# A change to a kernel

A Trainium2 kernel in raw Bass. Each change is traced through the code before it is run; then its result is given, and at the end why.

## The inputs

From the reference program:

~~~python
D_MODEL = 1024
BATCH = 1
SEQ = 256
DEPTH = 1
HEAD_DIM = 64
N_HEADS_MOBA = 8
N_HEADS_SB = 8
D_MOBA = N_HEADS_MOBA * HEAD_DIM
D_SB = N_HEADS_SB * HEAD_DIM
MOBA_BLOCK = 256
MOBA_TOP_K = 3
Q_CHUNK = 128
ROPE_THETA = 500000.0
ROPE_DIM = HEAD_DIM // 4
D_FF = 2816
FFN_RES = 0.5
EPS = 1e-6
D_IN = 3 * D_MOBA + 3 * D_SB + 2 * D_MODEL
NEG = -1e30
N_HEADS_FOX = 8
N_HEADS_DSA = 8
N_IDX_HEADS = 8
IDX_DIM = 64
TOPK_MAX = 256
Q_BLOCK = 128
N_BUCKETS = 32
MAX_DISTANCE = 128
NEG_INF = -1e30
FOX_W = N_HEADS_FOX * HEAD_DIM
DSA_W = N_HEADS_DSA * HEAD_DIM
IDX_Q_W = N_IDX_HEADS * IDX_DIM
IN_SPLITS = (FOX_W, FOX_W, FOX_W, N_HEADS_FOX,
             DSA_W, HEAD_DIM, HEAD_DIM,
             IDX_Q_W, IDX_DIM, N_IDX_HEADS,
             D_MODEL, D_MODEL)
IN_WIDTH = 3 * FOX_W + N_HEADS_FOX + DSA_W + 2 * HEAD_DIM + IDX_Q_W + IDX_DIM + N_IDX_HEADS + 2 * D_MODEL
_drawn_inputs = setup_inputs
def setup_inputs(seed=0):
    out = dict(first_inputs(seed))
    for name, value in second_inputs(seed + 1).items():
        if name != "x":
            out[name + "_2"] = value
    return out
def setup_inputs(seed=0):
    import zlib
    import numpy as np
    out = dict(_drawn_inputs(seed))
    spreads = {}
    factors = {'b_gate': 8.0,
     'ffn1_norm_2': 4.404,
     'mix_norm_2': 3.404,
     'b_forget_2': 41.151,
     'fox_q_norm_2': 8.0,
     'fox_k_norm_2': 8.0,
     'dsa_q_norm_2': 8.0,
     'dsa_k_norm_2': 8.0,
     'ffn2_norm_2': 7.235,
     'rel_bias_2': 3.108}
    for name, (base, spread) in spreads.items():
        noise = np.random.default_rng([zlib.crc32(name.encode()), seed]).standard_normal(out[name].shape)
        drawn = base * np.exp(spread * noise) if base else spread * noise
        out[name] = __import__('jax').numpy.asarray(drawn.astype(out[name].dtype))
    for name, factor in factors.items():
        out[name] = (out[name] * factor).astype(out[name].dtype)
    return out
~~~

## The kernel

This version passes the check below. Parts that the changes do not touch are left out, as marked.

~~~python
from contextlib import ExitStack
import concourse.bass as bass
from concourse import mybir
F32 = mybir.dt.float32
F32R = mybir.dt.float32r
I32 = mybir.dt.int32
ALU = mybir.AluOpType
ACT = mybir.ActivationFunctionType
AX_X = mybir.AxisListType.X
P = 128
SEQ = 256
DM = 1024
FF = 2816
HD = 64
NH = 8
HW = NH * HD
KC = DM // P
TT = SEQ // P
NB = 512
CH = 256
NCH = FF // CH
# ... lines 22 to 24 left out
SC = 384
# ... lines 26 to 42 left out
FIRST_OF = {"F0": 0, "F2": 1}
PAIRS = {"F0": 0, "F1": 2 * NCH - 2, "F2": 4 * NCH - 2, "F3": 6 * NCH - 4}
FFN_OF = {"F0": 0, "F1": 1, "F2": 2, "F3": 3}
# ... lines 46 to 64 left out
def items_of(b):
    if b == 0:
        out = [(10, "TR", ("qa", 0)), (11, "TR", ("ka", 0)), (12, "TR", ("qa", 1)), (14, "TR", ("ka", 1))]
        out += [(t, "SM", ("moba", h)) for h, t in enumerate((13, 15, 16, 17, 19, 20, 21, 22))]
# ... lines 69 to 75 stand in the diff
        out += [(t, "SM", ("fox", h)) for h, t in enumerate((21, 22, 23, 24, 25, 26, 27, 28))]
        out += [(29, "TR", ("dq", 0)), (30, "TR", ("dq", 1))]
# ... lines 78 to 81 left out
STACKED = ("qa", "kb", "iq", "fq", "dq")
def halves_of(it):
    kind, h = it.what if it.kind != "IX" else ("idx", it.what)
    return {"moba": [("qa", h // 4), ("ka", h // 4)], "sb": [("qb", h // 4), ("kb", h // 4)],
            "fox": [("fq", h // 4), ("fk", h // 4)], "dsa": [("dq", h // 4), ("dk", 0)],
            "idx": [("iq", h // 4), ("ik", 0)]}[kind]
def plan():
# ... lines 89 to 91 left out
    for b in (0, 1):
        for slot, kind, what in items_of(b):
# ... lines 94 to 100 stand in the diff
                it.ix = ix
                ix += 1
            if kind == "TR":
# ... lines 104 to 117 left out
ITEMS, FLAT = plan()
# ... lines 119 to 123 left out
C_ID, C_CAUSAL, C_PAST, C_ONE, C_LE, C_GE, C_ALL = 0, 128, 512, 896, 1024, 1152, 1280
def build(nc, a, out):
    ctx = ExitStack()
    with ctx:
        def sb(name, shape, dt=F32):
            return ctx.enter_context(nc.sbuf_tensor(name, shape, dt))
        def sem(name):
            return ctx.enter_context(nc.semaphore(name))
        banks = ctx.enter_context(nc.psum_tensor("banks", [P, 8, NB], F32))
        bank = [banks[:, i, :] for i in range(8)]
# ... lines 134 to 142 left out
        gain = [sb(f"gain{i}", [P, DM]) for i in range(2)]
        gate = sb("gate", [P, TT, 2 * DM])
        const = sb("const", [P, C_GE])
        small = sb("small", [P, 256])
        hid = ExitStack()
# ... lines 148 to 153 stand in the diff
        v_a = mb("v_a", [P, TT, HW])
        y = [mb("y_a", [P, TT, HW]), mb("y_b", [P, TT, HW])]
# ... lines 156 to 176 left out
        dk_rows = mb("dk_rows", [P, TT, 2 * HD])
        ik_twice, ik_rest = twice[1][:, 0, :], rest[1][:, 0:2, :]
        dv = mb("dv", [P, TT, HD])
        index, work = gate[:, 1, DM:DM + SC], gate[:, 0, DM:DM + SC]
        sel = mb("sel", [P, SC])
        toep = mb("toep", [P, NH, SEQ])
        hg = mb("hg", [P, 4])
# ... lines 184 to 189 stand in the diff
        def cum_bias(h):
            return cum_place(h // 2)[:, SC * (h % 2):SC * (h % 2 + 1)]
# ... lines 192 to 196 left out
        rstd = cols(14)
# ... lines 198 to 204 left out
        lgf = cols(16)
        lgt = cols(16)
# ... lines 207 to 217 left out
        head_squares = gate[:, :, 3 * NB:4 * NB]
        posi = gate[:, 1, 2 * SC:2 * SC + 2].bitcast(I32)
# ... lines 220 to 230 stand in the diff
        tri_ge = gate[:, 1, DM:DM + P]
        lag_rows = gate[0:NH, 1, SC:2 * SC]
# ... lines 233 to 245 left out
        ident_in = sem("ident_in")
# ... lines 247 to 253 left out
        rstd_done = sem("rstd_done")
        silu_done = sem("silu_done")
        h_done = sem("h_done")
# ... lines 257 to 265 stand in the diff
        pair_scaled = sem("pair_scaled")
        pair_silu = sem("pair_silu")
# ... lines 268 to 272 left out
        rows_ready = sem("rows_ready")
# ... lines 274 to 277 left out
        scored = sem("scored")
        read_a = sem("read_a")
# ... lines 280 to 297 left out
        indexed = sem("indexed")
        y_hi = sem("y_hi")
# ... lines 300 to 305 stand in the diff
        tri_in = sem("tri_in")
        tri_done = sem("tri_done")
# ... lines 308 to 311 left out
        mT_hi = sem("mT_hi")
# ... lines 313 to 319 stand in the diff
        b_row_in = [sem("b_row_in0"), sem("b_row_in1")]
# ... lines 321 to 329 left out
        ident = const[:, C_ID:C_ID + P]
        causal = const[:, C_CAUSAL:C_CAUSAL + SC]
        past = const[:, C_PAST:C_PAST + SC]
        ones = const[:, C_ONE:C_ONE + P]
        tri_le = const[:, C_LE:C_LE + P]
# ... lines 335 to 340 stand in the diff
        branch_w = [("w_branch_moba", "w_branch_sb"), ("w_branch_a_2", "w_branch_b_2")]
# ... lines 342 to 346 left out
        GAIN_OF = {"F0": 0, "M0": 1, "F1": 2, "Z": 3, "F2": 4, "M1": 5, "F3": 6}
# ... lines 348 to 359 left out
        def pairs_before(ph, c):
            return PAIRS[ph] + 2 * (c - FIRST[ph])
# ... lines 362 to 430 left out
        def _(sp):
# ... lines 432 to 460 left out
            sp.dma_start(ident, a["consts"][:, 0:P]).then_inc(ident_in, 16)
# ... lines 462 to 497 left out
        def _(pool):
            def zero_rest():
                for odd, r in ((0, slice(HD, P)), (1, slice(0, HD))):
                    for half in range(2):
# ... lines 502 to 507 stand in the diff
            for t in range(TT):
                pool.dma_start(posi[:, t:t + 1], a["positions"][0, t * P:(t + 1) * P]
                               .rearrange("(p o) -> p o", o=1)).then_inc(pos_in, 16)
# ... lines 511 to 527 stand in the diff
                    pool.dma_start(bias_rows, bias_row.rearrange("h (o c) -> h o c", o=1).to_broadcast([NH, P, SC]))\
                        .then_inc(vrow_out, 16)
                    pool.wait_ge(unit_used, BASE["F0"] + FFN_UNITS)
                    zero_rest()
                    pool.dma_start(tri_ge, a["consts"][:, C_GE:]).then_inc(tri_in, 16)
# ... lines 533 to 537 left out
                if m == 5:
                    pool.wait_ge(unit_used, BASE["F2"] + FFN_UNITS)
                    zero_rest()
                    skew = bass.AP(bias_rows.tensor, P - 1, [[SC - 1, P], [P * SC, NH], [1, SEQ]])
                    pool.wait_ge(vrow_out, 32)
                    pool.dma_start(toep[:], skew).then_inc(mix_in, 16)
                    for k, name in enumerate(("fox_q_norm_2", "fox_k_norm_2", "dsa_q_norm_2", "dsa_k_norm_2")):
                        for r in range(2):
# ... lines 546 to 553 stand in the diff
            pool.dma_start(gate[:, :, 0:2 * SC], cum_rows[0:4, :].rearrange("(t h) s -> t (h s)", t=2)
                           .partition_broadcast(P)).then_inc(cum_in, 16)
            for k in (2, 3):
                pool.dma_start(cum_place(k), cum_rows[2 * k:2 * k + 2, :].rearrange("h s -> (h s)")
                               .partition_broadcast(P)).then_inc(cum_in, 16)
            pool.wait_ge(cum_in, 48)
            pool.wait_ge(rows_ready, 5)
            for h in range(NH):
                ends = cum_bias(h).rearrange("p (k s) -> p k s", k=3)[:, 0:3:2, :]
                pool.tensor_tensor(ends, ends,
                                   causal[:, 0:P].rearrange("p (o s) -> p o s", o=1).to_broadcast([P, 2, P]),
                                   ALU.add).then_inc(cum_masked, 1)
            pool.wait_ge(evac_act, 24)
            chain = [0]
            def link(ins):
                chain[0] += 1
                ins.then_inc(pool_chain, 1)
                pool.wait_ge(pool_chain, chain[0])
            pool.wait_ge(rows_ready, 6)
            head_norm(pool, link, xg[:, :, 0:HW], NH).then_inc(dq_ready, 1)
            pool.wait_ge(selected, TT)
            dsa = [it for it in HEADS if it.b == 1 and it.what[0] == "dsa"]
            for h in range(NH):
                if h >= 2:
# ... lines 578 to 583 stand in the diff
            def link(ins):
                chain[0] += 1
                ins.then_inc(act_chain, 1)
                act.wait_ge(act_chain, chain[0])
            def split_hi(u):
# ... lines 589 to 592 left out
                act.activation(w_hi[u % SLOTS][:, 0:n], raw[u % RAWS][:, 0:n], ACT.Copy).then_inc(hi_done, 1)
            def turned_hi(ph, qs):
                for q in qs:
                    tt, n = quarters(ph)[q]
                    act.wait_ge(x_turned, 4 * PREP_OF[ph] + q + 1)
                    act.activation(xT_hi[:, 4 * n:4 * n + 4, tt * P:(tt + 1) * P],
                                   bank[turn_banks(ph)[q]][:].rearrange("p (k t) -> p k t", k=4),
                                   ACT.Copy).then_inc(xT_hi_done, 1)
            def first_x_hi(j):
                act.wait_ge(x_turned, j + 1)
                for i in range(2):
                    k = 2 * j + i
                    ins = act.activation(xT_hi[:, k, :], bank[4 + j][:, i * SEQ:(i + 1) * SEQ], ACT.Copy,
                                         scale=gain_cols[:, k:k + 1])
# ... lines 607 to 624 left out
            def first_silu(ph):
                for tt in range(TT):
# ... lines 627 to 630 left out
                    g = GAIN_OF[ph]
                    act.activation(gsil[tt], bank[tt][:, 0:CH], ACT.Silu,
                                   scale=rstd[:, 2 * g + tt:2 * g + tt + 1]).then_inc(silu_done, 1)
# ... lines 634 to 642 stand in the diff
                    act.wait_ge(pair_done, n // 2 + 1)
                else:
                    act.wait_ge(unit_used, BASE[ph] + 2 * c + 2)
                if c == 1 and p == 0 and ph in FIRST_OF:
                    act.wait_ge(h_done, 2 * FIRST_OF[ph] + 2)
                else:
                    act.wait_ge(pair_summed, n)
                b = pair_banks(c, p)
                act.activation(low_part, banks[:, b:b + 2, SEQ:NB], ACT.Copy).then_inc(low_copied, 1)
# ... lines 652 to 656 left out
            def pair_round(ph, c, p):
                n = pairs_before(ph, c) + p
                act.wait_ge(pair_h, n + 1)
                act.activation(hT_hi[:, 2 * c + p, :], pair_rows[p][:, 0, :], ACT.Copy).then_inc(pair_hi, 1)
            def ffn(ph):
                u0 = BASE[ph]
                if ph == "F0":
                    act.wait_ge(gain_copied, 1)
                    for u in range(2):
# ... lines 666 to 668 left out
                        else:
                            act.wait_ge(first_half[1], 16)
                            act.activation(gate_half(w_hi[1]), gate_half(raw[1]), ACT.Copy).then_inc(first_half_hi[1], 1)
# ... lines 672 to 674 left out
                        act.activation(up_half(w_hi[u]), up_half(raw[u]), ACT.Copy).then_inc(hi_done, 1)
# ... lines 676 to 679 left out
                if ph != "F2":
                    split_hi(u0 + 3)
                if ph in FIRST_OF:
                    act.wait_ge(rstd_done, GAIN_OF[ph] + 1)
                    first_silu(ph)
# ... lines 685 to 691 stand in the diff
                for c in range(FIRST[ph], NCH):
                    low(ph, c, 0)
                    if c > 0:
# ... lines 695 to 701 stand in the diff
                    split_hi(u0 + 5 + 2 * c)
                    pair_round(ph, c, 1)
                    if c < NCH - 1:
                        split_hi(u0 + 6 + 2 * c)
# ... lines 706 to 714 stand in the diff
                        act.activation(cosr, cosr, ACT.Sin).then_inc(sin_done, 1)
            def mixer(b):
                ph = ("M0", "M1")[b]
                g = GAIN_OF[ph]
# ... lines 719 to 724 left out
                def evac(j, tts=(0, 1)):
# ... lines 726 to 729 left out
                    if j == 0:
                        act.wait_ge(rstd_done, g + 1)
                    for tt in tts:
                        src = bank[2 * (j % 2) + tt]
                        wait_chunk(act, ph, j, tt)
                        if b == 0:
                            if j in (2, 5):
                                mv((v_a, v_b)[j // 3][:, tt, :], src[:], True)
                            else:
                                c0 = HW * (j % 3)
# ... lines 740 to 749 left out
                        else:
                            c0 = {0: 0, 2: 0, 3: 512, 5: 0}[j]
                            mv(xg[:, tt, c0:c0 + HW], src[:], True)
                def gate_rows(j):
                    fox = [it for it in HEADS if it.what[0] == "fox"]
                    if j < 8:
                        act.wait_ge(read_d, fox[3].read)
                    for tt in range(TT):
# ... lines 758 to 767 stand in the diff
                    S = bank[4 + it.i % 2]
                    if name == "dk":
                        act.activation(dk_twice[:], S[:, 0:SEQ], ACT.Copy, scale=hg[:, 3:4]).then_inc(qk_hi, 1)
                        return
                    if name == "ik":
                        act.activation(ik_twice, S[:, 0:SEQ], ACT.Copy).then_inc(qk_hi, 1)
                        return
                    scale = scale_of(name)
# ... lines 776 to 784 left out
                def exps(it):
                    act.wait_ge(read_d, it.read)
# ... lines 787 to 794 left out
                def scale_probs(it):
# ... lines 796 to 798 left out
                    act.activation(e[:, P:SC], e[:, P:SC], ACT.Copy, scale=rowinv[:, k + 1:k + 2]).then_inc(scaled_a, 1)
# ... lines 800 to 808 left out
                def guess_heads(k):
# ... lines 810 to 812 left out
                    act.activation(head_guess[:, c], head_guess[:, c], ACT.Exp, scale=-0.5).then_inc(heads_guessed, 1)
                def copy_turned(it):
# ... lines 815 to 817 left out
                    act.activation(probT[it.m % 2][:], head_bank(it)[:, 0:SC], ACT.Copy).then_inc(copied, 1)
# ... lines 819 to 827 left out
                def relu(it):
                    act.wait_ge(scored, it.i + 1)
                    if it.ix >= 2:
                        act.wait_ge(indexed, it.ix - 1)
                    act.activation(soft[it.ix % 2][:], bank[4 + it.i % 2][:, 0:SC], ACT.Relu,
                                   scale=HD ** -0.5).then_inc(read_a, 1)
                def y_round(br, n):
# ... lines 835 to 838 left out
                    else:
                        act.wait_ge(scored, HEADS[15 if b == 0 else 23].i + 1)
                    k = slice(2 * n, 2 * n + 2)
                    act.activation(yT_hi[br][:, k, :], y_cols[br][:, k, :], ACT.Copy).then_inc(y_hi, 1)
                for slot in range(LAST_SLOT):
# ... lines 844 to 855 left out
                    for it in ITEMS[b]:
                        if it.kind == "SM" and it.what[0] == "fox" and slot - it.slot == SM_AT["scale"]:
                            scale_probs(it)
                    for it in ITEMS[b]:
                        if it.kind == "SM" and slot - it.slot == SM_AT["exp"]:
                            exps(it)
                    if b == 1 and slot == 10:
                        act.wait_ge(logf, 1)
# ... lines 864 to 871 stand in the diff
                            turn(it)
# ... lines 873 to 888 left out
                    if b == 0 and slot == 13:
                        act.wait_ge(tri_in, 16)
                        act.activation(tri_r[:, P:2 * P], ones, ACT.Copy)
                        act.activation(tri_r[:, 0:P], tri_ge, ACT.Copy).then_inc(tri_done, 1)
# ... lines 893 to 904 left out
                for q, (tt, n) in enumerate(Q_MIX):
                    act.wait_ge(m_turned, 4 * b + q + 1)
                    act.activation(xT_hi[:, 4 * n:4 * n + 4, tt * P:(tt + 1) * P],
                                   bank[4 + q][:].rearrange("p (k t) -> p k t", k=4), ACT.Copy).then_inc(mT_hi, 1)
# ... lines 909 to 921 left out
        def _(dve):
            chain = [0]
            def link(ins):
                chain[0] += 1
                ins.then_inc(dve_chain, 1)
                dve.wait_ge(dve_chain, chain[0])
# ... lines 928 to 987 left out
            def rms(g):
                dve.wait_ge(squared, 2 * (g + 1))
                rsqrt(dve, link, 0, rstd[:, 2 * g:2 * g + 2], ss[:, 2 * g:2 * g + 2], 2, 1.0 / DM).then_inc(rstd_done, 1)
                dve.wait_ge(rstd_done, g + 1)
            def two_norms():
# ... lines 993 to 1002 left out
                rsqrt(dve, link, 0, rstd[:, 6:10], ss[:, 6:10], 4, 1.0 / DM).then_inc(rstd_done, 1)
                dve.wait_ge(rstd_done, 4)
                dve.tensor_tensor(r4, r4, r3, ALU.mult).then_inc(rstd_done, 1)
                dve.wait_ge(rstd_done, 5)
# ... lines 1007 to 1010 left out
            def first_hidden(ph):
                for tt in range(TT):
                    dve.wait_ge(silu_done, 2 * FIRST_OF[ph] + tt + 1)
                    dve.tensor_tensor(hs[tt], bank[tt][:, CH:2 * CH], gsil[tt], ALU.mult).then_inc(h_done, 1)
            def first_hidden_lo(ph):
# ... lines 1016 to 1028 stand in the diff
                dve.wait_ge(low_copied, n + 1)
                b = pair_banks(c, p)
                dve.tensor_tensor(pair_rows[p], banks[:, b:b + 2, 0:SEQ], low_part, ALU.add).then_inc(pair_summed, 1)
# ... lines 1032 to 1038 stand in the diff
            def pair_hidden(ph, c, p):
                n = pairs_before(ph, c) + p
# ... lines 1041 to 1048 left out
            def ffn(ph):
                u0 = BASE[ph]
                seam(ph)
                split_lo(u0 + 2)
                if ph == "F2":
# ... lines 1054 to 1060 stand in the diff
                    first_hidden(ph)
                    split_lo(u0 + 4)
# ... lines 1063 to 1088 left out
            def angles():
# ... lines 1090 to 1101 left out
                dve.tensor_scalar(cosr, cosr, -1.0, 1.5707963267948966, ALU.mult, ALU.add).then_inc(ang_done, 1)
            def mixer(b):
# ... lines 1104 to 1110 left out
                def rotate():
# ... lines 1112 to 1115 left out
                    for tt in range(TT):
# ... lines 1117 to 1125 left out
                        dve.tensor_tensor(x2, t[2], t[3], ALU.add).then_inc(rows_ready, 1)
# ... lines 1127 to 1140 left out
                def norm_heads(k):
# ... lines 1142 to 1151 left out
                    ins.then_inc(rows_ready, 1)
                def norm_dk():
# ... lines 1154 to 1157 left out
                    dve.tensor_copy(dk_rows[:, :, HD:2 * HD], dk_rows[:, :, 0:HD]).then_inc(rows_ready, 1)
                def narrow():
# ... lines 1160 to 1162 left out
                    for tt in range(TT):
                        ins = dve.tensor_tensor(lgf[:, 8 * tt:8 * tt + 8], lgf[:, 8 * tt:8 * tt + 8], bfor, ALU.add)
                    link(ins)
                    dve.scalar_tensor_tensor(lgt, lgf, -1.0, lgf, ALU.mult, ALU.max).then_inc(logf, 1)
                    dve.tensor_scalar(hg[:, 0:1], hg[:, 0:1], HD ** -0.5, None, ALU.mult)
                    link(dve.tensor_scalar(hg[:, 2:3], hg[:, 2:3], HD ** -0.5, None, ALU.mult))
# ... lines 1169 to 1174 stand in the diff
                        if tt == 0:
                            dve.wait_ge(b_row_in[j % 2], 16 * ((j - 6) // 2 + 1))
                        dve.scalar_tensor_tensor(gate[:, tt, (j - 6) * NB:(j - 5) * NB], bank[2 * (j % 2) + tt][:],
                                                 rstd[:, 2 * g + tt:2 * g + tt + 1], b_row[j % 2][:],
                                                 ALU.mult, ALU.add).then_inc(evac_dve, 1)
                def soften(it):
                    dve.wait_ge(scored, it.i + 1)
                    if it.softs >= 2:
                        dve.wait_ge(exped, it.softs - 1)
                    S, s = bank[4 + it.i % 2], score[it.m % 2]
# ... lines 1185 to 1207 left out
                def sb_clamp(it):
                    dve.wait_ge(scored, it.i + 1)
# ... lines 1210 to 1214 left out
                    dve.tensor_tensor(s[:], bank[4 + it.i % 2][:, 0:SC], past, ALU.add).then_inc(read_d, 1)
                    dve.wait_ge(read_d, it.read)
# ... lines 1217 to 1231 left out
                def accumulate(it):
                    h = it.what
                    dve.wait_ge(read_a, it.read)
# ... lines 1235 to 1252 left out
                def select(tt):
# ... lines 1254 to 1264 left out
                    dve.tensor_tensor(sel[:, c], sel[:, c], causal[:, c], ALU.add).then_inc(selected, 1)
                def turn_rest(it):
# ... lines 1267 to 1270 left out
                    S = bank[4 + it.i % 2]
# ... lines 1272 to 1281 left out
                    scale = scale_of(name)
# ... lines 1283 to 1312 left out
                for slot in range(LAST_SLOT):
# ... lines 1314 to 1334 left out
                    if b == 1:
                        if slot == 9:
# ... lines 1337 to 1342 stand in the diff
                        if slot == 18:
                            norm_heads(1)
                    rests = [it for it in ITEMS[b] if it.kind == "TR" and slot - it.slot == 1]
# ... lines 1346 to 1400 left out
            for q, (tt, n) in enumerate(Q_FFN):
                c = slice(n * NB, (n + 1) * NB)
                wait_quarter(dve, "F3", q)
                dve.scalar_tensor_tensor(x[:, tt, c], acc_bank("F3", tt, n)[:], half_rstd[:, tt:tt + 1], x[:, tt, c],
                                         ALU.mult, ALU.add).then_inc(gained, 1)
        @block.tensor
        def _(pe):
# ... lines 1408 to 1508 left out
            def pair_free(ph, c, p):
                if c >= FIRST[ph] + 2:
                    pe.wait_ge(pair_summed, pairs_before(ph, c - 2) + p + 1)
                elif c == 2 and p == 0:
# ... lines 1513 to 1533 stand in the diff
                for p in range(2):
# ... lines 1535 to 1541 stand in the diff
                pe.wait_ge(lo_done, u + 1)
# ... lines 1543 to 1548 left out
            def first_pairs(ph):
# ... lines 1550 to 1553 left out
                for p in range(2):
                    if p:
                        pe.wait_ge(gained, 4 * GAIN_OF[ph] + 4)
# ... lines 1557 to 1568 left out
            def turn_hidden(ph):
                for tt in range(TT):
                    pe.wait_ge(h_done, 2 * FIRST_OF[ph] + tt + 1)
                    for k in range(2):
# ... lines 1573 to 1585 stand in the diff
                else:
                    first_pairs(ph)
                for c in range(1, NCH):
                    pair_chunk(ph, c)
                for d in range(NCH):
                    u = BASE[ph] + 2 * NCH + d
                    pe.wait_ge(lo_done, u + 1)
                    if d < FIRST[ph]:
                        pe.wait_ge(hT_lo_done, FIRST_OF[ph] + 1)
                    else:
                        pe.wait_ge(pair_lo, pairs_before(ph, d) + 2)
                    if d == 0:
                        pe.wait_ge(pair_summed, pairs_before(ph, NCH - 1))
                    for q, (tt, n) in enumerate(Q_FFN):
                        if d == NCH - 1 and q == 3 and ph in NEXT:
                            turn_x(NEXT[ph], 0)
                        for k in range(2):
                            mh, ml = rows(u, DM, k, n * NB)
                            m = three(acc_bank(ph, tt, n)[:], lambda z: z[:, 2 * d + k, tt * P:(tt + 1) * P],
                                      hT_hi, hT_lo, mh, ml, d == 0 and k == 0, d == NCH - 1 and k == 1)
# ... lines 1606 to 1622 stand in the diff
                        pe.wait_ge(read_sem(was), was.read)
# ... lines 1624 to 1635 stand in the diff
                        if name in ("qa", "ka"):
                            pe.wait_ge(rows_ready, 2)
                        else:
                            pe.wait_ge(evac_act, {"qb": 8, "kb": 10}[name])
                    elif name == "iq":
# ... lines 1641 to 1645 left out
                    else:
                        pe.wait_ge(rows_ready, {"fq": 4, "dk": 5, "fk": 6}[name])
                    S = score_bank(it)
                    if name in ("dk", "ik"):
# ... lines 1650 to 1652 left out
                        ins.then_inc(scored, 1)
                        return
                    c0 = {"qa": 0, "ka": 512, "qb": 0, "kb": 512, "iq": 0, "fq": 0, "fk": 512, "dq": 0}[name]
# ... lines 1656 to 1660 left out
                    ins.then_inc(scored, 1)
# ... lines 1662 to 1675 left out
                def scores(it):
                    pe.wait_ge(read_d, max(t.read for t in ITEMS[b] if t.kind == "TR" and t.what in halves_of(it)))
                    S = score_bank(it)
                    st, m1, m2 = operands(it)
                    if it.kind == "SB":
# ... lines 1681 to 1683 left out
                        pe.matmul(S[:, SEQ:SC], st[:, P:SEQ], m2[:, P:SEQ], start=False, stop=True).then_inc(scored, 1)
                    else:
# ... lines 1686 to 1688 left out
                        pe.matmul(S[:, P:SC], st[:, P:SEQ], m2, start=False, stop=True).then_inc(scored, 1)
# ... lines 1690 to 1768 left out
                for slot in range(4, LAST_SLOT):
# ... lines 1770 to 1774 left out
                    for it in ITEMS[b]:
# ... lines 1776 to 1780 left out
                        if it.kind == "SM" and d == SM_AT["turn"]:
# ... lines 1782 to 1789 stand in the diff
                    tt, n = Q_MIX[q]
                    pe.wait_ge(merged, 8 * b + 4 + q + 1)
                    for k in range(4):
                        ins = pe.transpose(bank[4 + q][:, k * P:(k + 1) * P],
                                           xg[:, tt, n * NB + k * P:n * NB + (k + 1) * P], ident)
# ... lines 1795 to 1824 left out
def lag_buckets(n_buckets, max_distance, lags):
    import numpy as np
    exact = n_buckets // 2
    rel = np.maximum(lags, 1).astype(np.float32)
# ... lines 1829 to 1834 stand in the diff
    p, f = np.arange(P)[:, None], np.arange(P)[None, :]
    c[:, C_ID:C_ID + P] = p == f
    c[:, C_CAUSAL:C_CAUSAL + P] = c[:, C_CAUSAL + 2 * P:C_CAUSAL + 3 * P] = np.where(f <= p, 0, NEG)
    c[:, C_PAST:C_PAST + P] = c[:, C_PAST + 2 * P:C_PAST + 3 * P] = np.where(p < f, 0, NEG)
# ... lines 1839 to 1855 stand in the diff
            v = v[0]
        arrays["in_" + name] = v
        aps[name] = nc.dram_tensor("in_" + name, v.shape, mybir.dt.from_np(v.dtype), kind="ExternalInput").ap()
    o = nc.dram_tensor("result", (1, SEQ, DM), F32, kind="ExternalOutput").ap()
# ... lines 1860 to 1862 left out
~~~

## The check

Each version is built for the chip and then run in the instruction-level simulator with its race detector on. The run must end, and the outputs must be finite and agree with the reference within bounds. A version can fail by a data race, a semaphore race, a deadlock, NaN or inf, wrong values, a read of memory that it has not written, or a refusal by the build. The simulator fills memory that was never written with NaN and refuses most reads of bytes that still belong to an earlier tile. The race detector takes semaphore waits and drains, with what follows from them, as order. Queue order serves between TensorE's matmuls and transposes, except in the row-tile case below; on another engine it does not order a compute instruction's write after an earlier compute instruction's read, whatever the distance. It also counts as data races, when nothing orders them, two engines on one PSUM bank and 32-partition quadrant, reads included; two matmuls from different row tiles of one tiling mode into one bank and quadrant; and two Pool instructions in which different Q7 cores both read or both write the same 16 partitions, the cores being counted from each operand's start partition. A wait on an engine's compute instruction covers its earlier compute instructions. Most reads of SBUF or PSUM bytes last written under another tensor's name are refused, padding included.

## Change 1, to the kernel above

~~~diff
--- before.py
+++ after.py
@@ -69,7 +69,7 @@
         out += [(18, "TR", ("qb", 0)), (23, "TR", ("kb", 0)), (24, "TR", ("qb", 1)), (26, "TR", ("kb", 1))]
         out += [(t, "SB", ("sb", h)) for h, t in enumerate((25, 27, 28, 30, 31, 33, 34, 36))]
     else:
-        out = [(6, "TR", ("iq", 0)), (7, "TR", ("iq", 1)), (9, "TR", ("ik", 0)), (12, "CU", ())]
+        out = [(6, "TR", ("iq", 0)), (7, "TR", ("iq", 1)), (9, "TR", ("ik", 0))]
         out += [(t, "IX", h) for h, t in enumerate((10, 10, 11, 11, 12, 13, 13, 14))]
         out += [(16, "TR", ("fq", 0)), (17, "TR", ("dk", 0)), (18, "TR", ("fq", 1))]
         out += [(19, "TR", ("fk", 0)), (20, "TR", ("fk", 1))]
@@ -94,7 +94,7 @@
             it = Item()
             it.b, it.slot, it.kind, it.what, it.i, it.m = b, slot, kind, what, i, m
             it.m_odd = kind in ("SM", "SB") and m % 2 == 1
-            it.reader = "a" if kind in ("IX", "CU") else "d"
+            it.reader = "a" if kind == "IX" else "d"
             reads[it.reader] += 1
             it.read = reads[it.reader]
             if kind == "IX":
@@ -148,6 +148,7 @@
         with hid:
             hT_hi = hid.enter_context(nc.sbuf_tensor("hT_hi", [P, FF // P, SEQ], F32R))
             hT_lo = hid.enter_context(nc.sbuf_tensor("hT_lo", [P, FF // P, SEQ], F32R))
+            rstd_rows = hid.enter_context(nc.sbuf_tensor("rstd_rows", [P, SEQ], F32))[:]
         mix = ctx.enter_context(ExitStack())
         def mb(name, shape, dt=F32):
             return mix.enter_context(nc.sbuf_tensor(name, shape, dt))
@@ -184,6 +185,7 @@
         norm_cols = mb("norm_cols", [P, 4, 40])
         cum_last = mb("cum_last", [P, 2 * SC])
         ncum = cum_last[0:NH, 0:SC]
+        log_in = cum_last[0:NH, SC:SC + SEQ]
         def cum_place(k):
             return (gate[:, 0, 0:2 * SC], gate[:, 1, 0:2 * SC],
                     y[1][:].rearrange("p t c -> p (t c)")[:, 0:2 * SC], cum_last[:])[k]
@@ -220,11 +222,9 @@
         ki = gate[:, 1, 2 * SC + 2:2 * SC + 18].bitcast(I32)
         hs = [gate[:, 1, DM + t * CH:DM + (t + 1) * CH] for t in range(TT)]
         gsil = [gate[:, 0, DM + t * CH:DM + (t + 1) * CH] for t in range(TT)]
-        rstd_diag = gate[:, 0, 0:SEQ]
-        rstd_rows = gate[:, 1, DM:DM + SEQ]
         low_part = gate[:, 0, DM:DM + NB].rearrange("p (a s) -> p a s", a=2)
         pair_rows = [gate[:, i, DM + NB:2 * DM].rearrange("p (a s) -> p a s", a=2) for i in range(2)]
-        onehot = gate[0:32, 1, 0:SC]
+        bias_cols = gate[0:NH, 1, 0:32]
         gain_rows = gain[0][0:KC, 0:P]
         gain_cols = lgf[:, 0:KC]
         gain_zf = gate[:, 1, 0:DM]
@@ -257,9 +257,8 @@
         h_turned = sem("h_turned")
         hT_hi_done = sem("hT_hi_done")
         hT_lo_done = sem("hT_lo_done")
-        diag_done = sem("diag_done")
-        rows_mm = sem("rows_mm")
-        rows_copied = sem("rows_copied")
+        rstd_out = sem("rstd_out")
+        rows_in = sem("rows_in")
         pair_done = sem("pair_done")
         low_copied = sem("low_copied")
         pair_summed = sem("pair_summed")
@@ -300,6 +299,9 @@
         y_lo = sem("y_lo")
         scaled_a = sem("scaled_a")
         scaled_d = sem("scaled_d")
+        log_out = sem("log_out")
+        log_row_in = sem("log_row_in")
+        summed = sem("summed")
         cum_out = sem("cum_out")
         cum_in = sem("cum_in")
         cum_masked = sem("cum_masked")
@@ -313,7 +315,6 @@
         mT_lo = sem("mT_lo")
         logf = sem("logf")
         lnf = sem("lnf")
-        vrow_mm = sem("vrow_mm")
         vrow_sb = sem("vrow_sb")
         vrow_out = sem("vrow_out")
         table_in = sem("table_in")
@@ -335,6 +336,8 @@
         bias_row = nc.dram_tensor("bias_row", [NH, SC], F32).ap()
         bias_rows = nc.dram_tensor("bias_rows", [NH, P, SC], F32).ap()
         cum_rows = nc.dram_tensor("cum_rows", [NH, SC], F32).ap()
+        log_rows = nc.dram_tensor("log_rows", [NH, SEQ], F32).ap()
+        norm_rows = nc.dram_tensor("norm_rows", [4, SEQ], F32).ap()
         ffn_w = [("ffn1_w_gate", "ffn1_w_up", "ffn1_w_down"), ("ffn2_w_gate", "ffn2_w_up", "ffn2_w_down"),
                  ("ffn1_w_gate_2", "ffn1_w_up_2", "ffn1_w_down_2"),
                  ("ffn2_w_gate_2", "ffn2_w_up_2", "ffn2_w_down_2")]
@@ -502,6 +505,13 @@
                         pool.memset(rest[half][r, odd:4:2, :].bitcast(F32), 0.0)
                     ins = pool.memset(dk_rest[r, odd, :].bitcast(F32), 0.0)
                 ins.then_inc(zeroed, 1)
+            def spread_rows(ph):
+                f, g = FFN_OF[ph], GAIN_OF[ph]
+                pool.wait_ge(rstd_done, g + 1)
+                pool.dma_start(norm_rows[f].rearrange("(t p) -> p t", p=P), rstd[:, 2 * g:2 * g + 2],
+                               allow_slow_non_contiguous=True).then_inc(rstd_out, 16)
+                pool.wait_ge(rstd_out, 16 * (f + 1))
+                pool.dma_start(rstd_rows, norm_rows[f].partition_broadcast(P)).then_inc(rows_in, 16)
             for n in range(2):
                 pool.wait_ge(x_in[n], 16)
             pool.memset(freq[:, 0:1], INV_FREQ[0]).then_inc(gained, 4)
@@ -511,17 +521,25 @@
             for k in range(1, 8):
                 m = nc.gpsimd.memset(freq[:, k:k + 1], INV_FREQ[k])
             m.then_inc(freq_set, 1)
-            pool.dma_start(onehot, a["onehot"]).then_inc(table_in, 16)
-            pool.dma_start(lgt[0:32, 0:NH], a["rel_bias_2"]).then_inc(table_in, 16)
+            pool.dma_start(bias_cols, a["rel_bias_2"].rearrange("b h -> h b"), allow_slow_non_contiguous=True)\
+                .then_inc(table_in, 16)
             pool.wait_ge(hi_done, 4)
             pool.dma_start(const[:, P:C_ONE], a["consts"][:, P:C_ONE]).then_inc(const_in, 16)
             pool.dma_start(tri_le, a["consts"][:, C_LE:C_GE]).then_inc(const_in, 16)
+            spread_rows("F0")
             for m in range(1, 7):
                 if m >= 2:
                     pool.wait_ge(gain_in, 16 * (m - 1))
                     pool.wait_ge(gained, 4 * (5 if m == 5 else m - 1))
                 pool.dma_start(gain[m % 2][:], a[gains[m]].partition_broadcast(P)).then_inc(gain_in, 16)
+                if m == 4:
+                    spread_rows("F1")
+                    spread_rows("F2")
                 if m == 1:
+                    pool.wait_ge(table_in, 16)
+                    for k, (c0, c1) in lag_ranges():
+                        ins = pool.tensor_copy(lag_rows[:, c0:c1], bias_cols[:, k:k + 1].to_broadcast([NH, c1 - c0]))
+                    ins.then_inc(vrow_sb, 1)
                     pool.wait_ge(vrow_sb, 1)
                     pool.dma_start(bias_row, lag_rows).then_inc(vrow_out, 16)
                     pool.wait_ge(vrow_out, 16)
@@ -546,8 +564,13 @@
                             pool.dma_start(hg[r * HD:(r + 1) * HD, k:k + 1],
                                            a[name].rearrange("(d o) -> d o", o=1)).then_inc(mix_in, 16)
                     pool.dma_start(bfor, a["b_forget_2"].partition_broadcast(P)).then_inc(mix_in, 16)
-            cu = [it for it in ITEMS[1] if it.kind == "CU"][0]
-            pool.wait_ge(read_a, cu.read)
+            pool.wait_ge(rows_ready, 3)
+            for t in range(TT):
+                pool.dma_start(log_rows[:, t * P:(t + 1) * P].rearrange("h p -> p h"), lgf[:, NH * t:NH * t + NH],
+                               allow_slow_non_contiguous=True).then_inc(log_out, 16)
+            pool.wait_ge(log_out, 32)
+            pool.dma_start(log_in, log_rows).then_inc(log_row_in, 16)
+            pool.wait_ge(summed, 1)
             pool.dma_start(cum_rows, ncum).then_inc(cum_out, 16)
             pool.wait_ge(cum_out, 16)
             pool.wait_ge(squared, 12)
@@ -578,6 +601,7 @@
                     pool.wait_ge(read_d, dsa[h - 2].read)
                 pool.tensor_tensor(soft[h % 2][:, 0:P], sel[:, 0:P], toep[:, h, P:2 * P], ALU.add)
                 pool.tensor_tensor(soft[h % 2][:, P:SC], sel[:, P:SC], toep[:, h, :], ALU.add).then_inc(bias_ready, 1)
+            spread_rows("F3")
         @block.scalar
         def _(act):
             chain = [0]
@@ -634,9 +658,6 @@
             def first_hidden_hi(ph):
                 act.wait_ge(h_turned, FIRST_OF[ph] + 1)
                 act.activation(hT_hi[:, 0:2, :], bank[2].rearrange("p (k t) -> p k t", k=2), ACT.Copy).then_inc(hT_hi_done, 1)
-            def rstd_rows_in(ph):
-                act.wait_ge(rows_mm, FFN_OF[ph] + 1)
-                act.activation(rstd_rows, bank[3][:, 0:SEQ], ACT.Copy).then_inc(rows_copied, 1)
             def low(ph, c, p):
                 n = pairs_before(ph, c) + p
                 if p == 0:
@@ -685,7 +706,6 @@
                     split_hi(u0 + 4)
                     first_hidden_hi(ph)
                     split_hi(u0 + 5)
-                    rstd_rows_in(ph)
                     split_hi(u0 + 6)
                 else:
                     split_hi(u0 + 4)
@@ -695,7 +715,6 @@
                         pair_gate(ph, c, 0)
                     low(ph, c, 1)
                     if c == 0:
-                        rstd_rows_in(ph)
                         pair_gate(ph, c, 0)
                     pair_round(ph, c, 0)
                     pair_gate(ph, c, 1)
@@ -706,9 +725,6 @@
                 for s in range(NCH + 1, NCH + 6):
                     for u in next_units(ph, s):
                         split_hi(u)
-                    if ph == "F0" and s == NCH + 1:
-                        act.wait_ge(vrow_mm, 1)
-                        act.activation(lag_rows, bank[1][0:NH, 0:SC], ACT.Copy).then_inc(vrow_sb, 1)
                     if ph == "F0" and s == NCH + 2:
                         act.wait_ge(ang_done, 1)
                         act.activation(sinr, sinr, ACT.Sin).then_inc(sin_done, 1)
@@ -758,10 +774,6 @@
                         wait_chunk(act, ph, j, tt)
                         act.activation(gate[:, tt, (j - 6) * NB:(j - 5) * NB], bank[2 * (j % 2) + tt][:], ACT.Copy,
                                        scale=r(tt)).then_inc(gated, 1)
-                def sum_rows(it):
-                    act.wait_ge(scored, it.i + 1)
-                    act.activation(ncum[:, 0:P], bank[4 + it.i % 2][0:NH, 0:P], ACT.Copy, scale=-1.0)
-                    act.activation(ncum[:, P:SC], bank[4 + it.i % 2][0:NH, 0:SEQ], ACT.Copy, scale=-1.0).then_inc(read_a, 1)
                 def turn(it):
                     name, half = it.what
                     act.wait_ge(scored, it.i + 1)
@@ -864,8 +876,6 @@
                         link(act.activation(lgt, lgt, ACT.Exp, scale=-1.0))
                         act.activation(lgt, lgt, ACT.Ln, bias=1.0).then_inc(lnf, 1)
                     for it in ITEMS[b]:
-                        if slot - it.slot == 1 and it.kind == "CU":
-                            sum_rows(it)
                         if slot - it.slot == 1 and it.kind == "IX":
                             relu(it)
                         if slot - it.slot == 1 and it.kind == "TR":
@@ -1016,13 +1026,8 @@
                 dve.wait_ge(hT_hi_done, FIRST_OF[ph] + 1)
                 dve.tensor_tensor(hT_lo[:, 0:2, :], bank[2].rearrange("p (k t) -> p k t", k=2),
                                   hT_hi[:, 0:2, :], ALU.subtract).then_inc(hT_lo_done, 1)
-            def spread_rstd(ph):
+            def halve_rstd(ph):
                 g = GAIN_OF[ph]
-                if ph == "F0":
-                    dve.wait_ge(ident_in, 16)
-                for tt in range(TT):
-                    dve.tensor_scalar(rstd_diag[:, tt * P:(tt + 1) * P], ident, rstd[:, 2 * g + tt:2 * g + tt + 1],
-                                      None, ALU.mult).then_inc(diag_done, 1)
                 link(dve.tensor_scalar(half_rstd, rstd[:, 2 * g:2 * g + 2], 0.5, None, ALU.mult))
             def pair_sum(ph, c, p):
                 n = pairs_before(ph, c) + p
@@ -1032,7 +1037,7 @@
             def pair_scale(ph, c, p):
                 n = pairs_before(ph, c) + p
                 if c == FIRST[ph]:
-                    dve.wait_ge(rows_copied, FFN_OF[ph] + 1)
+                    dve.wait_ge(rows_in, 16 * (FFN_OF[ph] + 1))
                 dve.wait_ge(pair_summed, n + 1)
                 r = pair_rows[p][:, 0, :]
                 dve.tensor_tensor(r, r, rstd_rows, ALU.mult).then_inc(pair_scaled, 1)
@@ -1054,7 +1059,7 @@
                     two_norms()
                 else:
                     rms(GAIN_OF[ph])
-                spread_rstd(ph)
+                halve_rstd(ph)
                 if ph in FIRST_OF:
                     if ph == "F0":
                         split_lo(u0 + 3)
@@ -1169,6 +1174,11 @@
                 def log_f():
                     dve.wait_ge(lnf, 1)
                     dve.scalar_tensor_tensor(lgf, lgf, 0.0, lgt, ALU.min, ALU.subtract).then_inc(rows_ready, 1)
+                def sum_log():
+                    dve.wait_ge(log_row_in, 16)
+                    link(dve.tensor_tensor_scan(ncum[:, P:SC], log_in, log_in, 0.0, ALU.add, ALU.min))
+                    link(dve.tensor_scalar(ncum[:, P:SC], ncum[:, P:SC], -1.0, None, ALU.mult))
+                    dve.tensor_copy(ncum[:, 0:P], ncum[:, P:SEQ]).then_inc(summed, 1)
                 def gate_rows(j):
                     for tt in range(TT):
                         wait_chunk(dve, ph, j, tt)
@@ -1337,6 +1347,8 @@
                             narrow()
                         if slot == 11:
                             log_f()
+                        if slot == 14:
+                            sum_log()
                         if slot == 16:
                             norm_heads(0)
                             norm_dk()
@@ -1513,21 +1525,17 @@
                     pe.wait_ge(h_done, 2 * FIRST_OF[ph] + 2)
                 elif c == 2:
                     pe.wait_ge(hT_lo_done, FIRST_OF[ph] + 1)
-                if c == 2 and p == 1:
-                    pe.wait_ge(rows_copied, FFN_OF[ph] + 1)
             def pair_chunk(ph, c):
                 u = BASE[ph] + 2 * c
                 pe.wait_ge(lo_done, u + 1)
                 for p in range(2):
                     pair_free(ph, c, p)
                     pair_products(ph, c, 0, p, False)
-                if c == 1 and ph not in FIRST_OF:
-                    spread_rows(ph)
                 for p in range(2):
                     m = pair_products(ph, c, 0, p, True)
                 m.then_inc(unit_used, 1)
                 if c == 1 and ph == "F0":
-                    spread_rows(ph)
+                    turn_hidden(ph)
                 pair_second(ph, c)
             def pair_second(ph, c):
                 pe.wait_ge(lo_done, BASE[ph] + 2 * c + 2)
@@ -1535,7 +1543,7 @@
                     pair_products(ph, c, 1, p, True)
                 pair_products(ph, c, 1, 0, False).then_inc(pair_done, 1)
                 if c == 1 and ph == "F2":
-                    spread_rows(ph)
+                    turn_hidden(ph)
                 pair_products(ph, c, 1, 1, False).then_inc(unit_used, 1)
             def first_chunk(ph, tt, hf):
                 u = BASE[ph] + hf
@@ -1573,13 +1581,6 @@
                         ins = pe.transpose(bank[2][:, k * SEQ + tt * P:k * SEQ + (tt + 1) * P],
                                            hs[tt][:, k * P:(k + 1) * P], ident)
                 ins.then_inc(h_turned, 1)
-            def spread_rows(ph):
-                if ph in FIRST_OF:
-                    turn_hidden(ph)
-                else:
-                    pe.wait_ge(pair_summed, PAIRS[ph] + 2)
-                pe.wait_ge(diag_done, 2 * FFN_OF[ph] + 2)
-                pe.matmul(bank[3][:, 0:SEQ], ones, rstd_diag, start=True, stop=True).then_inc(rows_mm, 1)
             def ffn(ph):
                 if ph in FIRST_OF:
                     begin(ph, lambda tt, hf: first_chunk(ph, tt, hf))
@@ -1606,17 +1607,11 @@
                         if d == NCH - 1 and q < 3:
                             m.then_inc(tile_done, 1)
                     m.then_inc(unit_used, 1)
-                    if ph == "F0" and d == 1:
-                        pe.wait_ge(table_in, 32)
-                        pe.wait_ge(pair_summed, pairs_before(ph, NCH - 1) + 1)
-                        pe.matmul(bank[1][0:NH, 0:SC], lgt[0:32, 0:NH], onehot, start=True, stop=True)\
-                            .then_inc(vrow_mm, 1)
             def mixer(b):
                 ph = ("M0", "M1")[b]
                 u0 = BASE[ph]
                 if b == 0:
                     pe.wait_ge(const_in, 32)
-                    pe.wait_ge(vrow_sb, 1)
                 def score_bank(it):
                     if it.i >= 2:
                         was = FLAT[it.i - 2]
@@ -1624,12 +1619,6 @@
                     return bank[4 + it.i % 2]
                 def read_sem(was):
                     return read_d if was.reader == "d" else read_a
-                def sum_rows(it):
-                    pe.wait_ge(rows_ready, 3)
-                    S = score_bank(it)
-                    pe.matmul(S[0:NH, 0:P], lgf[:, 0:8], tri_le, start=True, stop=True)
-                    pe.matmul(S[0:NH, P:SEQ], lgf[:, 0:8], ones, start=True, stop=False)
-                    pe.matmul(S[0:NH, P:SEQ], lgf[:, 8:16], tri_le, start=False, stop=True).then_inc(scored, 1)
                 def turn(it):
                     name, half = it.what
                     if b == 0:
@@ -1782,8 +1771,6 @@
                             turn_probs(it)
                         if it.kind == "TR" and d == 0:
                             turn(it)
-                        if it.kind == "CU" and d == 0:
-                            sum_rows(it)
                         if it.kind in ("SM", "SB", "IX") and d == 0:
                             scores(it)
                 def turn_merged(q):
@@ -1829,6 +1816,11 @@
     large = exact + (np.log(rel / np.float32(exact)) / np.float32(np.log(max_distance / exact))
                      * np.float32(n_buckets - exact)).astype(np.int32)
     return np.where(lags < exact, lags, np.minimum(large, n_buckets - 1))
+def lag_ranges():
+    import numpy as np
+    bucket = lag_buckets(32, 128, np.maximum(SEQ - 1 - np.arange(SC), 0))
+    ends = [0] + [c for c in range(1, SC) if bucket[c] != bucket[c - 1]] + [SC]
+    return [(int(bucket[c0]), (c0, c1)) for c0, c1 in zip(ends, ends[1:])]
 def constants():
     import numpy as np
     c = np.zeros((P, C_ALL), np.float32)
@@ -1839,17 +1831,14 @@
     c[:, C_GE:C_GE + P] = p >= f
     c[:, C_ONE:C_ONE + P] = 1
     c[:, C_LE:C_LE + P] = p <= f
-    bucket = lag_buckets(32, 128, np.maximum(SEQ - 1 - np.arange(SC), 0))
-    onehot = (np.arange(32)[:, None] == bucket[None, :]).astype(np.float32)
-    return c, onehot
+    return c
 def kernel(**inputs):
     import numpy as np
     import concourse.bacc as bacc
     from concourse.bass_utils import run_bass_kernel_spmd
     nc = bacc.Bacc("TRN2", target_bir_lowering=False, num_devices=1)
     arrays, aps = {}, {}
-    consts, onehot = constants()
-    shape_only = {"consts": consts, "onehot": onehot}
+    shape_only = {"consts": constants()}
     for name, v in {**inputs, **shape_only}.items():
         v = np.ascontiguousarray(v)
         if v.ndim > 1 and v.shape[0] == 1 and name not in ("x", "positions"):
~~~

### Trace

1. Hunks in order.
- Items: ("CU") leaves list b=1; `reader` is "a" for IX only.
- `rstd_rows` becomes its own [P,256] fp32 tensor in `hid`. `log_in` is cum_last[0:8, 384:640]. `rstd_diag` and `onehot` go. `bias_cols` is gate[0:8,1,0:32].
- Semaphores: diag_done, rows_mm, rows_copied, vrow_mm leave; rstd_out, rows_in, log_out, log_row_in, summed arrive. DRAM gains `log_rows` [8,256] and `norm_rows` [4,256].
- Pool: `spread_rows` for F0, F1, F2, F3; lag rows filled by `tensor_copy`; log rows turned through DRAM.
- ScalarE: rstd copy, vrow copy, CU copy removed.
- VectorE: `halve_rstd`, waits on rows_in, `sum_log` at slot 14.
- TensorE: the ones matmuls into bank 3, the one into bank 1, and the CU matmuls removed, with their waits.
- Host: `lag_ranges`, `constants` returns one array.

2. Can the Pool queue block on `spread_rows`? The first waits for rstd_done 1, after hi_done 4. hi_done 4 comes from `split_hi(u0 + 3)`, which ScalarE issues before `first_silu`, so no row copy stands in front of it. Then rstd_out 16, then the broadcast adds 16 to rows_in, and VectorE at c=1 of F0 waits for 16*(0+1). Nothing in that loop comes back to Pool.

3. F1 and F2 sit after the gain load of m=4. That load waits gain_in 48 and gained 12, the latter being gain 2, i.e. F1's own x. `spread_rows("F1")` then waits rstd_done 3. F2 has g=4, so it waits 5; `two_norms` gives 4 and then 5, and gain 3 (m=3) and gain 4 (m=4) are already issued. m=5 waits gained 20, later than anything that needs it. rows_in: 32 for F1, 48 for F2, 64 for F3. F3 waits rstd_done 7 at the tail of Pool, after `bias_ready`, and M1 makes 6 before. No cycle.

4. Could increments mix? rstd_out is awaited fully each time. The next rows_in DMA needs a later rstd_done from VectorE, whose queue has already passed the earlier rows_in wait. The same fact orders the overwrite of `rstd_rows` after the last `r * rstd_rows` read. The DRAM write of norm_rows[f] is awaited before its read, as the Trainium skill's DMA page demands of dependent DMAs.

5. Shapes: norm_rows[f] viewed (t p)->p t is [128,2], source rstd[:, 2g:2g+2]. Element t*128+p receives token t*128+p. After broadcast every partition has the 256 values, what the diagonal times ones gave. F2 takes columns 8:10, which rstd_done 5 finalises.

6. Do `rstd_rows` bytes meet mix tensors? hT_hi and hT_lo take 22528 bytes each, so `rstd_rows` lies 45056 to 46080 above the hid base, and mix reuses that base. Which mix tensor holds those bytes stands in lines left out. Printed Pool writers of mix memory, such as `zero_rest`, toep and hg, wait for unit_used BASE + FFN_UNITS of F0 or F2; TensorE's last units follow pair_summed and pair_lo, hence the row reads. F1's write waits rstd_done 3, which follows M0's residual; F3's waits 7. A mix tensor over bytes 45056 to 46080 filled during an FFN would clash; that declaration is not printed.

7. Bias rows. `bias_cols` [8,32] is rel_bias turned, table_in 16 awaited. `lag_ranges`: c=0 has lag 255, bucket 31; c=255..383 has lag 0, bucket 0, one range; between, single columns or runs. Ranges cover 0..384 without gap. The copies all start at partition 0, on Pool's first core, and write disjoint columns; the last carries vrow_sb and covers the earlier ones. Pool on SBUF, fp32, step-0 source: legal. Value lag_rows[h,c] = bias[bucket(c),h], equal to the one-hot product.

8. Is lag_rows (gate[0:8,1,384:768]) free that early? posi starts at 768, ki ends at 786, hs starts at 1024, pair_rows at 1536. bias_cols lies inside the old onehot span, which had to survive F0. Other gate users in omitted lines cannot be judged. Its DMA read is closed by vrow_out 16 before `zero_rest`.

9. Removed TensorE waits. rows_copied at c=2,p=1 protected, in bank 3, the result of a matmul that no longer exists; bank 2 keeps `hT_lo_done`. In F1 the removed pair_summed PAIRS+2 stood before the same bank-3 matmul; c=2 still waits through `c >= FIRST[ph] + 2`. vrow_sb in M0 protected bank 1's ScalarE read, now gone. `turn_hidden` is still called at c=1 for F0 and F2, in the old places, so h_turned reaches 1 and 2.

10. VectorE loses ident_in with the only ident read seen in that function. half_rstd is written after rms self-waits, so its older reads are ordered.

11. CU removal: i, read and banks derive from FLAT, and relu alone now increments read_a, with IX alone counted. `score_bank` uses FLAT[i-2], so parity shifts consistently. `HEADS[23]` should index head items; its definition is left out, yet IX precede the heads and `HEADS[15]`/`HEADS[23]` fit lists of SM and SB.

12. Log path: log_f gives rows_ready 3. Pool writes lgf[:, 8t:8t+8] ([128,8]) to log_rows columns; log_out 32 awaited; log_in loads [8,256]; log_row_in 16; VectorE slot 14. Slot 11 precedes 14 on VectorE, and norms giving 4 to 6 come later; Pool needs only 3 here. No deadlock.

13. Scan: state = min(l + state, l), start 0. lgf = min(x,0) - ln(1+exp(-|x|)) is never positive, so the state is never positive and rounding cannot put l+state above l: the min keeps the sum. In and out are [8,256], both inputs in the same quadrant. The link, the negation, the link, then columns 128:256 copied to 0:128 reproduce the old three-block row [first, first, second]. No overlap of log_in (384:640) with ncum (0:384). `cum_place(3)` overwrites cum_last only after summed and cum_out.

14. Weighing: counts, orders and values close. The riskiest new access is the broadcast DMA into `rstd_rows`, which shares bytes with mix; `pool.wait_ge(rstd_done, g + 1)` orders it after the previous users, with the identity of the overlaid mix tensor unseen. The forecast is a pass.

Verdict before the run: it passes the check (chance of passing: 77 in 100).

### Result

The version passed the check. It also gave the right result on a Trainium2 chip.

## Why change 1 passed

A near version deadlocked:

~~~text
DeadlockException: Deadlock detected!
simulate(): machine quiescent with 8 timeline(s) still parked — deadlock:
  Core 0: DVE is stuck at I-4468 (EventSemaphore, just before kernel.py:1042): rows_in (Sem136) is 48 and must be >= 64. Everything found on this core that adds to it has run; PL I-714 (DMACopy, kernel.py:514) is the last in program order.
  Core 0: ACT is stuck at I-2374 (Activation, kernel.py:676): pair_scaled (Sem140) is 62 and must be >= 63. DVE I-4469 (TensorTensor, kernel.py:1042) would add 1, but comes 1 instruction after I-4468, where DVE is stuck; 21 more instructions would add to it.
[cut]
~~~

From that version to this one:

~~~diff
--- before.py
+++ after.py
@@ -602,4 +602,5 @@
                 pool.tensor_tensor(soft[h % 2][:, 0:P], sel[:, 0:P], toep[:, h, P:2 * P], ALU.add)
                 pool.tensor_tensor(soft[h % 2][:, P:SC], sel[:, P:SC], toep[:, h, :], ALU.add).then_inc(bias_ready, 1)
+            spread_rows("F3")
         @block.scalar
         def _(act):
~~~

The easiest place to break is the rstd row of the last FFN. TensorE used to spread it in place. Now VectorE waits `dve.wait_ge(rows_in, 16 * (FFN_OF[ph] + 1))`, and only Pool's `spread_rows` adds to `rows_in`, 16 per call. F3 has `FFN_OF` 3, so it needs 64, which means four calls: F0, F1, F2 and the tail `spread_rows("F3")`.

The near version lacks only that tail line. Its message matches: `rows_in` is 48 and must reach 64, and everything that adds to it has run. ScalarE is stuck because `pair_scaled` is 62, which is `PAIRS["F3"]` = 6 * 11 - 4, so F3's first pair was never scaled.

The tail call cannot block itself. It waits for `rstd_done` 7, which `rms` gives before VectorE meets the `rows_in` wait. What Pool does before it belongs to M1, ending with the `bias_ready` additions. The earlier calls also stand ahead of their consumers: F1 and F2 come after the m = 4 gain load and before m = 5, whose `gained` threshold is 20.

The deciding rule comes from the code and the message: a wait needs enough increments, none of them queued behind its own result. The version also gave the right result on the chip.

The trace in hindsight. The forecast was right. Steps 2 and 3 decided it: they counted `rows_in` 16, 32, 48, 64 and placed F3's call at Pool's tail behind `rstd_done` 7, exactly the call whose absence deadlocks the near version. Step 6 left the mix tensor over bytes 45056 to 46080 unnamed, step 8 left other `gate` users open, and step 11 inferred the contents of `HEADS`; all three rested on left-out lines. The pass settles these for the simulator's run, and the chip gave the right result too.

To carry over. When a broadcast computed in place moves to another engine's queue, count one producer call for each phase that waits on its semaphore, the last phase included, and check that nothing ahead of each call on that queue needs what the waiting phase produces behind its wait.
